# A change to a kernel

A Trainium2 kernel in raw Bass. Each change is traced through the code before it is run; then its result is given, and at the end why.

## The inputs

From the reference program:

~~~python
D_MODEL = 1024
BATCH = 1
SEQ = 2048
DEPTH = 2
DEC_BATCH = 8
DEC_SEQ = 1
PAST_LEN = 4096
PAGE_SIZE = 128
A_WIDTH = D_MODEL // 2
A_GROUPS = 4
A_GROUP_DIM = A_WIDTH // A_GROUPS
CHUNK = 128
B_WIDTH = D_MODEL // 2
B_BLOCKS = 8
B_BLOCK_DIM = B_WIDTH // B_BLOCKS
CONV_W = 4
LRU_C = 8.0
C_HEADS = 16
C_HEAD_DIM = D_MODEL // C_HEADS
C_WIDTH = C_HEADS * C_HEAD_DIM
Q_BLOCK = 128
ATTN_SCALE = C_HEAD_DIM ** -0.5
IN0 = 3 * A_WIDTH + 2 * B_WIDTH
IN1 = 4 * C_WIDTH + C_HEADS
EPS = 1e-6
kernel_name = "hybrid_gmlp_rglru_fox_step"
_drawn_inputs = setup_inputs
def setup_inputs(seed: int = 0) -> dict:
    key = jax.random.key(seed)
    ks = jax.random.split(key, 32)
    n_pages = PAST_LEN // PAGE_SIZE
    used = DEC_BATCH * n_pages
    n_pool = used + max(1, used // 4)
    nrm = lambda k, shape, scale: jax.random.normal(k, shape, jnp.float32) * scale
    page_table = jax.random.permutation(ks[0], n_pool)[:used].reshape(DEC_BATCH, n_pages).astype(jnp.int32)
    a0 = jax.random.uniform(ks[1], (B_WIDTH,), jnp.float32, 0.9, 0.999)
    return {
        "x_prompt": nrm(ks[2], (BATCH, SEQ, D_MODEL), 1.0),
        "x_sample": nrm(ks[3], (DEC_BATCH, DEC_SEQ, D_MODEL), 1.0),
        "state_lru_conv": nrm(ks[4], (DEC_BATCH, CONV_W - 1, B_WIDTH), 1.0),
        "state_lru_h": nrm(ks[5], (DEC_BATCH, B_WIDTH), 0.5),
        "cache_k": nrm(ks[6], (n_pool, PAGE_SIZE, C_HEADS, C_HEAD_DIM), 1.0),
        "cache_v": nrm(ks[7], (n_pool, PAGE_SIZE, C_HEADS, C_HEAD_DIM), 1.0),
        "cache_logf": jax.nn.log_sigmoid(3.0 + nrm(ks[8], (n_pool, PAGE_SIZE, C_HEADS), 1.0)),
        "page_table": page_table,
        "norm0_g": 1.0 + nrm(ks[9], (D_MODEL,), 0.02),
        "w_in0": nrm(ks[10], (D_MODEL, IN0), D_MODEL ** -0.5),
        "gmlp_v_g": 1.0 + nrm(ks[11], (A_GROUPS, A_GROUP_DIM), 0.02),
        "gmlp_w_s": nrm(ks[12], (A_GROUPS, CHUNK, CHUNK), CHUNK ** -0.5),
        "gmlp_b_s": 1.0 + nrm(ks[13], (A_GROUPS, CHUNK), 0.02),
        "lru_conv_w": nrm(ks[14], (CONV_W, B_WIDTH), CONV_W ** -0.5),
        "lru_conv_b": nrm(ks[15], (B_WIDTH,), 0.02),
        "lru_w_r": nrm(ks[16], (B_BLOCKS, B_BLOCK_DIM, B_BLOCK_DIM), B_BLOCK_DIM ** -0.5),
        "lru_b_r": nrm(ks[17], (B_BLOCKS, B_BLOCK_DIM), 0.02),
        "lru_w_i": nrm(ks[18], (B_BLOCKS, B_BLOCK_DIM, B_BLOCK_DIM), B_BLOCK_DIM ** -0.5),
        "lru_b_i": nrm(ks[19], (B_BLOCKS, B_BLOCK_DIM), 0.02),
        "lru_lambda": jnp.log(a0) - jnp.log1p(-a0),
        "w_out0": nrm(ks[20], (A_WIDTH + B_WIDTH, D_MODEL), (A_WIDTH + B_WIDTH) ** -0.5),
        "norm1_g": 1.0 + nrm(ks[21], (D_MODEL,), 0.02),
        "w_in1": nrm(ks[22], (D_MODEL, IN1), D_MODEL ** -0.5),
        "fox_b_f": 3.0 + nrm(ks[23], (C_HEADS,), 0.1),
        "q_norm_g": 1.0 + nrm(ks[24], (C_HEAD_DIM,), 0.02),
        "k_norm_g": 1.0 + nrm(ks[25], (C_HEAD_DIM,), 0.02),
        "w_out1": nrm(ks[26], (C_WIDTH, D_MODEL), C_WIDTH ** -0.5),
    }
def setup_inputs(seed=0):
    import zlib
    import numpy as np
    out = dict(_drawn_inputs(seed))
    spreads = {}
    factors = {'gmlp_v_g': 2.724,
     'gmlp_b_s': 8.0,
     'lru_b_r': 8.0,
     'lru_b_i': 6.424,
     'norm1_g': 2.727,
     'q_norm_g': 8.0,
     'k_norm_g': 2.872}
    for name, (base, spread) in spreads.items():
        noise = np.random.default_rng([zlib.crc32(name.encode()), seed]).standard_normal(out[name].shape)
        drawn = base * np.exp(spread * noise) if base else spread * noise
        out[name] = __import__('jax').numpy.asarray(drawn.astype(out[name].dtype))
    for name, factor in factors.items():
        out[name] = (out[name] * factor).astype(out[name].dtype)
    return out
~~~

## The kernel

This version passes the check below. Parts that the changes do not touch are left out, as marked.

~~~python
import concourse.bass as bass
from concourse import mybir
from contextlib import ExitStack
F32 = mybir.dt.float32
F32R = mybir.dt.float32r
U32 = mybir.dt.uint32
I32 = mybir.dt.int32
ACT = mybir.ActivationFunctionType
ALU = mybir.AluOpType
AX = mybir.AxisListType
ds = bass.ds
P = 128
# ... lines 13 to 17 left out
        _, s.T, s.D = a["x_prompt"].shape
        s.B = a["x_sample"].shape[0]
        s.KB = s.D // P
        s.AW = s.D // 2
        s.G = s.AW // P
        s.H, s.HD = a["cache_k"].shape[2], a["cache_k"].shape[3]
        s.POOL = a["cache_k"].shape[0]
        s.PG = a["page_table"].shape[1]
        s.NT = s.T // P
        s.TS = s.T + s.B
# ... lines 28 to 37 left out
class Stage:
    def __init__(s, nc, ctx, name):
        s.nc, s.ctx, s.name, s.used = nc, ctx, name, []
        ctx.callback(s.end)
    def end(s):
        if s.used:
            s.nc.clear_and_free_semaphores(s.used)
            s.nc.all_engine_barrier()
    def sb(s, n, shape, dt=F32):
        return s.ctx.enter_context(s.nc.sbuf_tensor(f"{s.name}_{n}", shape, dt))
    def ps(s, n, shape):
        return s.ctx.enter_context(s.nc.psum_tensor(f"{s.name}_{n}", shape, F32))
    def sem(s, n):
        s.used.append(s.nc.alloc_semaphore(name=f"{s.name}_{n}"))
        return s.used[-1]
    def sems(s, names):
        return [s.sem(n) for n in names.split()]
# ... lines 55 to 63 left out
def split3(nc, out, lhs, rhs, k, nk):
    nc.tensor.matmul(out, lhs[0], rhs[0], start=(k == 0), stop=False)
    nc.tensor.matmul(out, lhs[0], rhs[1], start=False, stop=False)
    return nc.tensor.matmul(out, lhs[1], rhs[0], start=False, stop=(k == nk - 1))
def setup(nc, z, a, C):
    with ExitStack() as ctx:
        S = Stage(nc, ctx, "su")
# ... lines 71 to 76 left out
        ps = S.ps("ps", [P, 3, 512])
# ... lines 78 to 93 left out
        block = ctx.enter_context(nc.Block())
        @block.sync
        def _(sp):
            for dst, src in loads:
                sp.dma_start(dst, src).then_inc(loaded, 16)
            sp.wait_ge(loaded, 16 * len(loads))
        @block.gpsimd
        def _(pool):
            fills = [(C.ident, 0.0), (C.pairsum, 0.0), (C.onescol, 1.0), (C.eps, EPS)]
            for t, v in fills:
                nc.gpsimd.memset(t[:], v).then_inc(filled, 1)
            pool.wait_ge(filled, len(fills))
            nc.gpsimd.affine_select(out=C.ident[:], in_=C.ident[:], compare_op=ALU.not_equal, fill=1.0, base=0,
                                    pattern=[[-1, P]], channel_multiplier=1).then_inc(picked, 1)
            for x in range(2):
                pool.wait_ge(picked, 1 + x)
                nc.gpsimd.memset(C.pairsum[x * z.HD:(x + 1) * z.HD, x * z.HD:(x + 1) * z.HD], 1.0).then_inc(picked, 1)
            pool.wait_ge(picked, 3)
            pool.wait_ge(copied, 1)
            nc.gpsimd.affine_select(out=C.wst[:], in_=C.wst[:], compare_op=ALU.is_ge, fill=0.0, base=0,
                                    pattern=[[0, z.G], [1, P]], channel_multiplier=-1).then_inc(wmask, 1)
            pool.wait_ge(wmask, 1)
        @block.tensor
        def _(pe):
            pe.wait_ge(loaded, 16 * len(loads))
            pe.wait_ge(picked, 1)
            for g in range(z.G):
                nc.tensor.transpose(ps[:, 0, g * P:(g + 1) * P], ws[:, g, :], C.ident[:])
            for g in range(z.G):
                nc.tensor.transpose(ps[:, 1, g * 3 * z.B:(g + 1) * 3 * z.B], st[:, g * P:(g + 1) * P],
                                    C.ident[0:3 * z.B, 0:3 * z.B])
            for g in range(z.G):
                last = nc.tensor.transpose(ps[:, 2, g * z.B:(g + 1) * z.B], sh[:, g * P:(g + 1) * P],
                                           C.ident[0:z.B, 0:z.B])
            last.then_inc(turned, 1)
        @block.scalar
        def _(act):
            act.wait_ge(loaded, 16 * len(loads))
            nc.scalar.activation(t1[:], lam[:], ACT.Abs).then_inc(lnd, 1)
            act.wait_ge(lnd, 1)
            nc.scalar.activation(t1[:], t1[:], ACT.Exp, scale=-1.0).then_inc(lnd, 1)
            act.wait_ge(lnd, 2)
            nc.scalar.activation(t1[:], t1[:], ACT.Ln, bias=1.0).then_inc(lnd, 1)
        @block.vector
        def _(dve):
            dve.wait_ge(turned, 1)
            nc.vector.tensor_copy(C.wst[:].rearrange("p g t -> p (g t)"), ps[:, 0, 0:z.G * P]).then_inc(copied, 1)
            nc.vector.tensor_copy(C.stc[:].rearrange("p g r -> p (g r)"), ps[:, 1, 0:z.G * 3 * z.B]).then_inc(dv, 1)
            nc.vector.tensor_copy(C.h0[:].rearrange("p g b -> p (g b)"), ps[:, 2, 0:z.G * z.B]).then_inc(dv, 1)
            dve.wait_ge(loaded, 16 * len(loads))
            dve.wait_ge(picked, 1)
            for g in range(z.G):
                nc.vector.tensor_scalar(C.w00[:, g, :], C.ident[0:z.B, 0:z.B], w00[:, g:g + 1], None,
                                        ALU.mult).then_inc(dv, 1)
            nc.vector.tensor_scalar(C.qg[:], C.qg[:], z.HD ** -0.5, None, ALU.mult).then_inc(dv, 1)
            dve.wait_ge(lnd, 3)
            nc.vector.tensor_scalar(C.lsc[:], lam[:], -1.0, 0.0, ALU.mult, ALU.max).then_inc(dv, 1)
            dve.wait_ge(dv, 4 + z.G)
            nc.vector.tensor_tensor(C.lsc[:], C.lsc[:], t1[:], ALU.add).then_inc(dv, 1)
            dve.wait_ge(dv, 5 + z.G)
            nc.vector.tensor_scalar(C.lsc[:], C.lsc[:], -LRU_C, None, ALU.mult).then_inc(dv, 1)
            dve.wait_ge(dv, 6 + z.G)
def tiles_stage(nc, z, C, name, x_of, norm_g=None, xh=None, xl=None, mix=None, w_out=None, x_out=None, lsum=None):
    with ExitStack() as ctx:
        S = Stage(nc, ctx, name)
        proj, norm = mix is not None, norm_g is not None
        xt = S.sb("x", [P, 2, z.D])
        x_in = S.sems("x_in0 x_in1")
        (x1d, sqd, stdd, rcd, xnd, trd, hid, lod, prd, mxd, rbd, rl, padded) = S.sems(
            "x1 squared std rstd xn turned hi lo product mixed spread rl padded")
        w_in, m_in, l_in = S.sem("w_in"), S.sems("m_in0 m_in1"), S.sem("l_in")
        x_st = S.sems("x_st0 x_st1")
        g_in, exd = S.sems("g_in expanded")
# ... lines 167 to 172 left out
        if proj:
            wo = S.sb("wo", [P, z.KB, z.D])
            mt = S.sb("mt", [P, 2, z.KB, P])
            pp = S.ps("pp", [P, 2, z.D])
        if lsum is not None:
            md = S.sb("md", [P, 2, z.KB, P])
            ls = S.sb("ls", [z.H, z.TS])
            expand = S.sb("expand", [z.H, z.D])
            rb = S.ps("rb", [P, 2, z.KB, P])
        block = ctx.enter_context(nc.Block())
# ... lines 183 to 192 left out
        def _(sp):
# ... lines 194 to 211 left out
            def store(n, s, rows, col):
                sp.wait_ge(x1d, n + 1)
                sp.dma_start(x_out(col, rows), xt[0:rows, s, :]).then_inc(x_st[s], 16)
# ... lines 215 to 231 left out
        def _(act):
            def hi(n, s, rows, col):
                act.wait_ge(trd, n + 1)
                nc.scalar.activation(xh[:, :, ds(col, rows)], tp[:, s, :, 0:rows], ACT.Copy).then_inc(hid, 1)
            def step(n, s, rows, col, first):
                if proj:
                    act.wait_ge(x1d, n + 1)
                else:
                    act.wait_ge(x_in[s], 8 * (n - s) + 16)
                nc.scalar.activation(sq[0:rows], xt[0:rows, s, :], ACT.Square,
                                     accum_out=st[0:rows, s, 0:1]).then_inc(sqd, 1)
                act.wait_ge(sqd, n + 1)
                nc.scalar.activation(st[0:rows, s, 1:2], st[0:rows, s, 0:1], ACT.Sqrt, scale=1.0 / z.D,
                                     bias=C.eps[0:rows]).then_inc(stdd, 1)
                if first is not True:
                    hi(n - 1, 1 - s, P, col - P)
            if norm:
                steps(act, step)
                hi(z.NT, 0, z.B, z.T)
        @block.gpsimd
        def _(pool):
            if norm and z.TP > z.TS:
                nc.gpsimd.memset(xh[:, :, z.TS:z.TP].bitcast(F32), 0.0).then_inc(padded, 1)
                nc.gpsimd.memset(xl[:, :, z.TS:z.TP].bitcast(F32), 0.0).then_inc(padded, 1)
                pool.wait_ge(padded, 2)
            if lsum is not None:
                nc.gpsimd.memset(expand[:], 1.0).then_inc(exd, 1)
                pool.wait_ge(exd, 1)
                nc.gpsimd.affine_select(out=expand[:], in_=expand[:], compare_op=ALU.is_ge, fill=0.0, base=0,
                                        pattern=[[1, z.D]], channel_multiplier=-z.HD).then_inc(exd, 1)
                pool.wait_ge(exd, 2)
                nc.gpsimd.affine_select(out=expand[:], in_=expand[:], compare_op=ALU.is_ge, fill=0.0, base=z.HD - 1,
                                        pattern=[[-1, z.D]], channel_multiplier=z.HD).then_inc(exd, 1)
        @block.vector
        def _(dve):
# ... lines 267 to 270 left out
            def divide(n, s, rows, first):
                dve.wait_ge(rbd, n + 1)
                dve.wait_ge(m_in[s], 8 * (n - s) + 16)
                if first is None:
                    dve.wait_ge(prd, n - 1)
                nc.vector.tensor_tensor(md[:, s, :, 0:rows], mt[:, s, :, 0:rows], rb[:, s, :, 0:rows],
                                        ALU.mult).then_inc(mxd, 1)
# ... lines 278 to 304 left out
        def _(pe):
# ... lines 306 to 313 left out
            def spread(n, s, rows, col, first):
# ... lines 315 to 320 left out
            def product(n, s, rows, first):
                if lsum is not None:
                    pe.wait_ge(mxd, n + 1)
                else:
                    pe.wait_ge(m_in[s], 8 * (n - s) + 16)
                if first is None:
                    pe.wait_ge(x1d, n - 1)
                for half in range(z.D // 512):
                    cols = slice(half * 512, half * 512 + 512)
                    for k in range(z.KB):
                        last = nc.tensor.matmul(pp[0:rows, s, cols], lhs[:, s, k, 0:rows], wo[:, k, cols],
                                                start=(k == 0), stop=(k == z.KB - 1))
                last.then_inc(prd, 1)
# ... lines 334 to 366 left out
def layer0(nc, z, a, C, xh, xl, mixed, out):
    TILES = 5
    cols = [z.AW, 0, 2 * z.AW, 3 * z.AW, 4 * z.AW]
    wslot = [j % 2 for j in range(TILES)]
    T, TS, TP, CW, NCH = z.T, z.TS, z.TP, z.CW, z.NCH
    WW = TP + z.TAPS - 1
    with ExitStack() as ctx:
        S = Stage(nc, ctx, "l0")
        raw = S.sb("raw", [P, z.KB, P])
        wh = S.sb("wh", [P, 2, z.KB, P], F32R)
        wl = S.sb("wl", [P, 2, z.KB, P], F32R)
# ... lines 378 to 384 left out
        rows = S.sb("rows", [z.TAPS - 1 + z.B, 2, z.AW])
# ... lines 386 to 392 left out
        block = ctx.enter_context(nc.Block())
        @block.sync
        def _(sp):
            def chunk(g):
                for j in range(TILES):
                    wait_apart(sp, lo, TILES * g + j, wz, 2)
                    sp.dma_start(raw[:], a["w_in0"][:, ds(cols[j] + P * g, P)].rearrange("(k p) n -> p k n", p=P)).then_inc(raw_in, 16)
                    if j == 0:
                        sp.wait_ge(wz, 2)
                        sp.wait_ge(gated, 2 * NCH * g)
                        for x in range(2):
                            d = slice(64 * x, 64 * x + 64)
                            sp.dma_start(wr[d, d], a["lru_w_r"][ds(2 * g + x, 1)].rearrange("o i j -> (o i) j")).then_inc(wg_in, 16)
                            sp.dma_start(wi[d, d], a["lru_w_i"][ds(2 * g + x, 1)].rearrange("o i j -> (o i) j")).then_inc(wg_in, 16)
            each(sp, z.G, chunk)
        @block.gpsimd
        def _(pool):
            nc.gpsimd.memset(wr[:], 0.0).then_inc(wz, 1)
            nc.gpsimd.memset(wi[:], 0.0).then_inc(wz, 1)
            K = z.TAPS - 1
            pool.dma_start(out["lru_conv_sample"][:, 0:K - 1, :], a["state_lru_conv"][:, 1:K, :]).then_inc(kst, 16)
            def chunk(g):
                wait_apart(pool, vready, 2 * g + 2, wz, 2)
                pool.dma_start(out["gmlp_v_sample"][:, 0, ds(P * g, P)], vs[:]).then_inc(vst, 16)
                wait_apart(pool, amix, QT * g + QT, wz, 2)
                pool.dma_start(mixed[ds(P * g, P), 0:TS], W[1][:, 0:TS]).then_inc(ast, 16)
                wait_apart(pool, bready, g + 1, wz, 2)
                pool.dma_start(mixed[ds(z.AW + P * g, P), 0:TS], W[1][:, 0:TS]).then_inc(bst, 16)
            each(pool, z.G, chunk)
            pool.wait_ge(kcopy, 2)
            pool.dma_start(out["lru_conv_prompt"][0], rows[0:K, 0, :]).then_inc(kst, 16)
            pool.dma_start(out["lru_conv_sample"][:, K - 1, :], rows[K:K + z.B, 0, :]).then_inc(kst, 16)
            pool.dma_start(out["lru_h_prompt"], rows[K - 1:K, 1, :]).then_inc(kst, 16)
            pool.dma_start(out["lru_h_sample"], rows[K:K + z.B, 1, :]).then_inc(kst, 16)
            pool.wait_ge(kst, 16 * 5)
            pool.wait_ge(vst, 16 * z.G)
            pool.wait_ge(ast, 16 * z.G)
            pool.wait_ge(bst, 16 * z.G)
        @block.tensor
        def _(pe):
# ... lines 433 to 441 left out
            def chunk(g):
# ... lines 443 to 446 left out
                for q in range(QT):
                    if q >= 2:
                        pe.wait_ge(vcopy, QT * g + q - 1)
                    for t in range(4 if q < z.NQ else 1):
                        n = P if q < z.NQ else z.B
                        col = (4 * q + t) * P
# ... lines 453 to 456 left out
                for q in range(QT):
# ... lines 458 to 460 left out
                    if q < z.NQ:
                        for t in range(4):
                            col = (4 * q + t) * P
# ... lines 464 to 633 left out
def project1(nc, z, a, C, xh, xl, D, out):
    T, TS, TP, CW, NCH, B = z.T, z.TS, z.TP, z.CW, z.NCH, z.B
    QT = z.NQ + 1
    with ExitStack() as ctx:
        S = Stage(nc, ctx, "p1")
        raw = S.sb("raw", [P, z.KB, P])
        wh = S.sb("wh", [P, 2, z.KB, P], F32R)
        wl = S.sb("wl", [P, 2, z.KB, P], F32R)
# ... lines 642 to 645 left out
        rows = S.sb("rows", [P, 2, 4, P])
# ... lines 647 to 654 left out
        cols = [0, z.D, 2 * z.D, 3 * z.D]
        block = ctx.enter_context(nc.Block())
# ... lines 657 to 714 left out
        def _(pe):
# ... lines 716 to 735 left out
            def turn_quad(src, q, bank, done):
                for t in range(4 if q < z.NQ else 1):
                    n = P if q < z.NQ else B
                    col = (4 * q + t) * P
# ... lines 740 to 774 left out
            nc.tensor.transpose(px[2][0:B, 0:z.H], A[0:z.H, T:TS], C.ident[0:z.H, 0:z.H]).then_inc(fturn, 1)
        @block.scalar
        def _(act):
            def split_hi(p, j):
# ... lines 779 to 781 left out
                nc.scalar.activation(wh[:, j % 2], raw[:], ACT.Copy).then_inc(hi, 1)
            def v_rows(p, c):
                for q in range(2 * QT * c // NCH, min(QT, 2 * QT * (c + 1) // NCH)):
# ... lines 785 to 787 left out
                    if q < z.NQ:
                        act.wait_ge(rst[q % 2], 16 * (z.NQ * p + q // 2))
                        nc.scalar.activation(rows[:, q % 2].rearrange("p t n -> p (t n)"), px[q % 2][:], ACT.Copy).then_inc(vrcopy, 1)
                    else:
                        nc.scalar.activation(srow[:, 2], px[q % 2][0:B, 0:P], ACT.Copy).then_inc(vrcopy, 1)
            def evacuate(p, j, dst, func, squares=None, after=lambda c: None):
                for c in range(NCH):
                    cs = slice(c * CW, (c + 1) * CW)
# ... lines 796 to 799 left out
                    nc.scalar.activation(dst[:, cs], pb[c][:, 0:CW], func).then_inc(evac, 1)
                    after(c)
            def root(p, x):
                for c in range(NCH):
                    act.wait_ge(ssum, 2 * NCH * p + x * NCH + c + 1)
                    nc.scalar.activation(R[x][:, c * CW:(c + 1) * CW], px[c % 3][:, 0:CW], ACT.Sqrt, scale=1.0 / z.HD,
                                         bias=C.eps[:]).then_inc(rooted, 1)
            def pair(p, last=False):
# ... lines 808 to 811 left out
                evacuate(p, 0, A, ACT.Copy, R[0])
                split_hi(p, 2)
                act.wait_ge(lst, 32 * p)
                evacuate(p, 1, Bk, ACT.Copy, R[1])
# ... lines 816 to 819 left out
                nc.scalar.activation(Hh[:].bitcast(F32R), A[:], ACT.Copy).then_inc(hidone, 1)
# ... lines 821 to 823 left out
                evacuate(p, 2, A, ACT.Copy)
# ... lines 825 to 831 left out
                nc.scalar.activation(Hh[:].bitcast(F32R), Bk[:], ACT.Copy).then_inc(hidone, 1)
# ... lines 833 to 835 left out
            N = z.PAIRS
            split_hi(N, 0)
            act.wait_ge(rcopy, NK * N)
            act.wait_ge(vrcopy, QT * N)
            act.wait_ge(hst, 32 * N)
            for c in range(NCH):
                act.wait_ge(proj, 4 * N * NCH + c + 1)
# ... lines 843 to 849 left out
        @block.vector
        def _(dve):
            def split_lo(p, j):
                dve.wait_ge(hi, 4 * p + j + 1)
                nc.vector.tensor_tensor(wl[:, j % 2], raw[:], wh[:, j % 2].bitcast(F32), ALU.subtract).then_inc(lo, 1)
            def normalise(p, x, t, g):
                dve.wait_ge(rooted, 2 * NCH * p + (x + 1) * NCH)
                nc.vector.reciprocal(R[x][:], R[x][:]).then_inc(recd, 1)
                dve.wait_ge(recd, 2 * p + x + 1)
                dve.wait_ge(evac, (4 * p + x + 1) * NCH)
                nc.vector.scalar_tensor_tensor(out=t[:], in0=t[:], scalar=g[:], in1=R[x][:], op0=ALU.mult,
                                               op1=ALU.mult).then_inc(normed, 1)
            def low_part(p, x, t):
                dve.wait_ge(hidone, 2 * p + x + 1)
                dve.wait_ge(normed, 2 * p + x + 1)
                nc.vector.tensor_tensor(R[x][:].bitcast(F32R), t[:], Hh[:], ALU.subtract).then_inc(lodone, 1)
# ... lines 866 to 890 left out
            N = z.PAIRS
            dve.wait_ge(lo, 4 * N)
            nc.vector.memset(raw[:, :, z.H:P], 0.0).then_inc(padw, 1)
            dve.wait_ge(padw, 1)
            split_lo(N, 0)
            dve.wait_ge(gst, 16 * N)
            nc.vector.memset(R[0][0:z.H, 0:T], 1.0).then_inc(fdve, 1)
            dve.wait_ge(fact, NCH + 3)
            nc.vector.scalar_tensor_tensor(out=A[0:z.H], in0=A[0:z.H], scalar=0.0, in1=Hh[0:z.H], op0=ALU.min,
                                           op1=ALU.subtract).then_inc(fdve, 1)
            dve.wait_ge(fdve, 2)
            dve.wait_ge(lst, 32 * N)
            nc.vector.tensor_tensor_scan(Bk[0:z.H, 0:T], R[0][0:z.H, 0:T], A[0:z.H, 0:T], 0.0, ALU.mult, ALU.add).then_inc(fdve, 1)
            dve.wait_ge(fdve, 3)
            nc.vector.tensor_scalar(R[1][0:z.H, 0:T].bitcast(F32R), Bk[0:z.H, 0:T], -1.0, None, ALU.mult).then_inc(fdve, 1)
            dve.wait_ge(fturn, 3)
            dve.wait_ge(rst0, 16 * z.NQ * N)
            dve.wait_ge(srst, 48 * N)
            nc.vector.tensor_copy(rows[:, 0].rearrange("p t n -> p (t n)")[:, 0:z.NT * z.H], px[0][:, 0:z.NT * z.H]).then_inc(fcopy, 1)
            nc.vector.tensor_scalar(C.nckt[:].rearrange("p t h -> p (t h)"), px[1][:, 0:z.NT * z.H], -1.0, None, ALU.mult).then_inc(fcopy, 1)
            nc.vector.tensor_copy(srow[:, 0, 0:z.H], px[2][0:B, 0:z.H]).then_inc(fcopy, 1)
            dve.wait_ge(fcopy, 3)
def past(nc, z, a, C, out):
    with ExitStack() as ctx:
        S = Stage(nc, ctx, "pa")
# ... lines 916 to 923 left out
        pl = S.ps("pl", [P, 512])
        pt = [S.ps(f"pt{x}", [P, 512]) for x in range(2)]
        idx_in, l_in, new_in, made, totd, latm, dv, turned, copied, scand = S.sems("idx_in l_in new_in made tot later dv turned copied scanned")
        block = ctx.enter_context(nc.Block())
        @block.sync
        def _(sp):
            for n in range(NG):
                sp.dma_start(idx[:, n:n + 1], a["page_table"][n * z.SB:(n + 1) * z.SB, :].rearrange("b g -> (b g)")
                             .rearrange("(q o) -> q o", o=1)).then_inc(idx_in, 16)
            sp.dma_start(lnew[:], out["logf_sample"].rearrange("b o h -> o (b h)")).then_inc(new_in, 16)
        @block.gpsimd
        def _(pool):
            nc.gpsimd.memset(ones[:], 1.0).then_inc(made, 1)
            nc.gpsimd.memset(later[:], 1.0).then_inc(made, 1)
            nc.gpsimd.memset(C.decay[:, :, :, z.PG:z.PX], NEG).then_inc(made, 1)
            pool.wait_ge(made, 3)
            nc.gpsimd.affine_select(out=later[:], in_=later[:], compare_op=ALU.is_gt, fill=0.0, base=0,
                                    pattern=[[-1, z.GP]], channel_multiplier=1).then_inc(made, 1)
            pool.wait_ge(made, 4)
            lv = later[:].rearrange("q (b g) -> q b g", g=z.PG)
            nc.gpsimd.affine_select(out=lv, in_=lv, compare_op=ALU.is_ge, fill=0.0, base=z.PG - 1,
                                    pattern=[[z.PG, z.SB], [0, z.PG]], channel_multiplier=-1).then_inc(made, 1)
            pool.wait_ge(idx_in, 16 * NG)
            for n in range(NG):
                pool.indirect_dma_start(out=L[:, n, :], out_offset=None, in_=a["cache_logf"].rearrange("n p h -> n (p h)"),
                                        in_offset=bass.IndirectOffsetOnAxis(ap=idx[:, n:n + 1].bitcast(U32), axis=0)).then_inc(l_in, 16)
            pool.wait_ge(l_in, 16 * NG)
        @block.tensor
        def _(pe):
            pe.wait_ge(made, 5)
            for n in range(NG):
                pe.wait_ge(totd, n + 1)
                nc.tensor.matmul(pl[0:z.GP, n * z.H:(n + 1) * z.H], later[:], tot[:, n, :], start=True, stop=True).then_inc(latm, 1)
            m = 0
            for n in range(NG):
                pe.wait_ge(dv, 3 * n + 3)
                for h4 in range(0, z.H, 4):
                    if m >= 2:
                        pe.wait_ge(copied, m - 1)
                    for h in range(4):
                        last = nc.tensor.transpose(pt[m % 2][:, h * z.GP:(h + 1) * z.GP], cum[:, n, h4 + h, :], C.ident[0:z.GP, 0:z.GP])
                    last.then_inc(turned, 1)
                    m += 1
        @block.vector
        def _(dve):
            dve.wait_ge(made, 1)
            dve.wait_ge(l_in, 16 * NG)
            for n in range(NG):
                lv = L[:, n, :].rearrange("q (t h) -> q t h", h=z.H)
                for h in range(z.H):
                    last = nc.vector.tensor_tensor_scan(cum[:, n, h, :], ones[:], lv[:, :, h], 0.0, ALU.mult, ALU.add)
# ... lines 975 to 977 left out
            for n in range(NG):
                dve.wait_ge(latm, NG)
                dve.wait_ge(totd, n + 1)
                nc.vector.tensor_tensor(tot[:, n, :], tot[:, n, :], pl[0:z.GP, n * z.H:(n + 1) * z.H], ALU.add).then_inc(dv, 1)
                dve.wait_ge(dv, 3 * n + 1)
                nc.vector.tensor_scalar(cum[:, n], cum[:, n], -1.0, None, ALU.mult).then_inc(dv, 1)
                dve.wait_ge(dv, 3 * n + 2)
                nc.vector.tensor_tensor(cum[:, n], cum[:, n], tot[:, n, :].rearrange("q (h o) -> q h o", o=1).broadcast_to([z.GP, z.H, P]),
                                        ALU.add).then_inc(dv, 1)
# ... lines 987 to 995 left out
            nc.vector.tensor_scalar(C.decay[0:1, :, :, z.PG:z.PX].rearrange("p b h o -> p (b h o)"), lnew[:], -1.0, None,
                                    ALU.mult).then_inc(copied, 1)
            dve.wait_ge(copied, m + 1)
def attention(nc, z, a, C, D, out):
    T, TS, B, H, HD, PG, PX = z.T, z.TS, z.B, z.H, z.HD, z.PG, z.PX
    NC = T // 512
    HR = HD + 1
# ... lines 1003 to 1007 left out
    with ExitStack() as ctx:
        S = Stage(nc, ctx, "at")
# ... lines 1010 to 1013 left out
        KM = [S.sb(f"km_{s}", [HR, T], F32R) for s in range(2)]
        V = [S.sb(f"v_{s}", [P, z.NT, HR]) for s in range(2)]
        SG = [S.sb(f"sg_{s}", [HD, T]) for s in range(2)]
# ... lines 1017 to 1035 left out
        rl = S.sb("rl", [P, 2])
        headmask = S.sb("headmask", [P, z.D])
        cm = S.sb("cm", [P, z.D])
        atts = S.sb("atts", [P, z.KB, B])
        sgs = S.sb("sgs", [P, z.KB, B])
        ones = S.sb("ones", [H, B])
        MX = [S.ps(f"mx{x}", [P, 512]) for x in range(2)]
        ST = [S.ps(f"st{x}", [P, 512]) for x in range(2)]
        O = S.ps("o", [P, 512])
        MR = S.ps("mr", [1, 512])
        CV = S.ps("cv", [P, 2, 512])
        (mdone, mread, mnd, mrd, rowd, qk, ex, pv, oed, oea, onesd, pt_in, knew_in, vnew_in, qb_in, kred, sdd,
         smaxd, sall, ssub, sexp, ssum, sl4, slmm, srcp, vdone, vmask, vatt, vcopy, made, masked, sgs_in, fin, fst, sl1, rlw, dvm, sdiag, sspread, smhd) = S.sems(
            "max_product max_read max_neg max_turned max_row scores weights summed left_dve left_act ones_set table_in knew_in vnew_in"
            " qb_in k_reduced decayed smax sall ssub sexp ssum sl4 slsum srcp vpages vmasked vatt vcopied made masked sgs_in final fstored sl1 rl_bounded masks_rounded sdiag sspread smhd")
        ld = S.sems("head_in0 head_in1")
        ogst = S.sems("out_stored0 out_stored1")
        kmul = S.sems("k_times_q_pool k_times_q_dve")
        k_in = S.sems("k_in0 k_in1 k_in2 k_in3")
        v_in = S.sems("v_in0 v_in1")
# ... lines 1056 to 1110 left out
        block = ctx.enter_context(nc.Block())
        def head_load(eng, h, s, x):
            hs = ds(HD * h, HD)
            dst, src = ((Q2[s][0:HD], D.qh[hs, :]), (KM[s][0:HD], D.kh[hs, :]), (KM[s][HD:HR], D.nck[ds(h, 1), :]),
                        (K1[s][0:HD], D.kh[hs, :]), (K1[s][HD:P], D.kh[hs, :]), (Q1[s][0:HD], D.qh[hs, :]),
                        (Q1[s][HD:P], D.ql[hs, :]), (K2[s][0:HD], D.kl[hs, :]), (SG[s][:], D.sg[hs, 0:T]),
                        (V[s][:, :, 0:HD], out["v_prompt"][0, :, ds(h, 1), :].rearrange("(t r) o d -> r t (o d)", r=P)))[x]
            eng.dma_start(dst.bitcast(F32), src).then_inc(ld[s], 16)
        def times_query(eng, ops, i, g):
# ... lines 1120 to 1125 left out
            ops.tensor_tensor(kp[:, g % 4], kp[:, g % 4], qb[:], ALU.mult).then_inc(kmul[g % 2], 1)
# ... lines 1127 to 1133 left out
        @block.sync
        def _(sp):
            def page(dst, cache, n):
                r = sp.value_load(pt[0:1, ds(n, 1)], min_val=0, max_val=z.POOL - 1)
                return sp.dma_start(dst, cache[ds(r, 1)].rearrange("o p h d -> p (o h d)"))
            def query(b):
                sp.dma_start(qb[:], D.qs[ds(b, 1), :].rearrange("o d -> (o d)").partition_broadcast(P)).then_inc(qb_in, 16)
            def run(i, seq, first, last):
                for w in seq:
# ... lines 1143 to 1152 left out
                    elif w[0] == "KR":
# ... lines 1154 to 1157 left out
                        if g == PG - 4:
                            sp.dma_start(kp[0:1, 0, :], out["k_sample"][ds(i, 1)].rearrange("o t h d -> (o t) (h d)")).then_inc(knew_in, 16)
# ... lines 1160 to 1171 left out
            def values(b, r, end):
# ... lines 1173 to 1177 left out
                elif r == VG - 2:
                    sp.dma_start(vp[0:1, 0, 0, :], out["v_sample"][ds(b, 1)].rearrange("o t h d -> (o t) (h d)")).then_inc(vnew_in, 16)
# ... lines 1180 to 1198 left out
            sp.dma_start(sgs[:], D.sg[:, T:TS].rearrange("(k p) b -> p k b", p=P)).then_inc(sgs_in, 16)
            sp.wait_ge(fin, 2)
            sp.dma_start(D.att[:, T:TS].rearrange("(k p) b -> p k b", p=P), atts[:]).then_inc(fst, 16)
            sp.dma_start(D.lsum[:, T:TS], ones[:]).then_inc(fst, 16)
            sp.wait_ge(fst, 32)
        @block.gpsimd
        def _(pool):
            nc.gpsimd.memset(sw[:], 0.0).then_inc(made, 1)
            for s in range(2):
                nc.gpsimd.memset(V[s][:, :, HD:HR], 1.0).then_inc(made, 1)
# ... lines 1209 to 1213 left out
            nc.gpsimd.affine_select(out=maskf[:], in_=maskf[:], compare_op=ALU.is_ge, fill=NEG, base=0,
                                    pattern=[[-1, P]], channel_multiplier=1).then_inc(masked, 1)
            for base, mult, off in ((0, 1, 0), (HD - 1, -1, 0)):
                for x in range(4):
                    pool.wait_ge(masked, (3 if mult == 1 else 7) + x)
                    hm = headmask[32 * x:32 * x + 32, :]
                    nc.gpsimd.affine_select(out=hm, in_=hm, compare_op=ALU.is_ge, fill=0.0, base=base,
                                            pattern=[[mult, z.D]], channel_multiplier=-mult * HD).then_inc(masked, 1)
            pool.wait_ge(masked, 11)
            for s in range(2):
                nc.gpsimd.memset(K2[s][HD:HR].bitcast(F32), 1.0).then_inc(made, 1)
                nc.gpsimd.memset(Q2[s][HD:HR].bitcast(F32), 1.0).then_inc(onesd, 1)
            pool.wait_ge(made, 7)
            pool.wait_ge(onesd, 2)
            def run(i, seq, first):
                pages = 0
                for w in seq:
# ... lines 1231 to 1233 left out
                    elif w[0] == "OE":
# ... lines 1235 to 1237 left out
                        pool.dma_start(D.att[ds(HD * h, HD), 512 * c:512 * c + 512], og[s][0:HD]).then_inc(ogst[s], 16)
                        wait_apart(pool, oea, 2 * NC * i + u + 1, made, 7)
                        pool.dma_start(D.lsum[ds(h, 1), 512 * c:512 * c + 512], og[s][HD:HR]).then_inc(ogst[s], 16)
                    elif w[0] == "LD" and w[2] == 0:
                        s = w[1]
                        if not (first and s == 0):
                            wait_apart(pool, kmul[0], KX[0] * i + pages, made, 7)
                            wait_apart(pool, pv, NS * i + s * (NS // 2), made, 7)
                            nc.gpsimd.memset(Q2[1 - s][HD:HR].bitcast(F32), 1.0).then_inc(onesd, 1)
# ... lines 1247 to 1251 left out
        @block.tensor
        def _(pe):
            def run(i, seq, first):
                for w in seq:
# ... lines 1256 to 1278 left out
                    elif w[0] == "QK":
# ... lines 1280 to 1286 left out
                        ks = slice(kb * P, (kb + 1) * P)
# ... lines 1288 to 1312 left out
                    elif w[0] in ("VG", "VN"):
# ... lines 1314 to 1321 left out
                        for half in range(z.D // 512):
                            for g in range(4 if w[0] == "VG" else 1):
                                src = vp[:, r % 2, g]
                                last = nc.tensor.matmul(CV[32 * g:32 * g + 32, half, :], sw[:, 4 * r + g, :],
                                                        src[:, 512 * half:512 * half + 512], start=(r == 0),
                                                        stop=(r == (PG // 4 if g == 0 else PG // 4 - 1)))
                        last.then_inc(vdone, 1)
                    elif w[0] == "VA":
                        pe.wait_ge(vmask, i)
                        for k in range(z.KB):
# ... lines 1332 to 1337 left out
        @block.scalar
        def _(act):
            def run(i, seq, first):
                for w in seq:
                    if w[0] == "QK":
# ... lines 1343 to 1346 left out
                        nc.scalar.activation(W[n % 3][:, 0:wd], ST[n % 2][:, 0:wd], ACT.Exp,
                                             bias=C.nckt[:, kb, ds(2 * i + u // NC, 1)]).then_inc(ex, 1)
                    elif w[0] == "MR":
# ... lines 1350 to 1352 left out
                        nc.scalar.activation(Q2[s][HD:HR, 512 * c:512 * c + 512], MR[0:1, :], ACT.Copy).then_inc(rowd, 1)
                    elif w[0] == "OE":
# ... lines 1355 to 1357 left out
                        nc.scalar.activation(og[u % 2][HD:HR, :], O[HD:HR, :], ACT.Copy).then_inc(oea, 1)
# ... lines 1359 to 1371 left out
        @block.vector
        def _(dve):
            def run(i, seq, first):
                for w in seq:
# ... lines 1376 to 1384 left out
                    elif w[0] == "OE":
# ... lines 1386 to 1389 left out
                        nc.vector.tensor_tensor(og[u % 2][0:HD, :], O[0:HD, :], SG[s][:, 512 * c:512 * c + 512], ALU.mult).then_inc(oed, 1)
                    elif w[0] == "KM" and w[1] % 2 == 1:
                        times_query(dve, nc.vector, i, w[1])
                    elif w[0] == "KR":
                        g = w[1]
                        dve.wait_ge(kmul[g % 2], KX[g % 2] * i + g // 2 + 1)
                        nc.vector.tensor_reduce(sc[:, :, g], kp[:, g % 4].rearrange("p (h d) -> p h d", d=HD), AX.X, ALU.add).then_inc(kred, 1)
                    elif w[0] == "SD":
# ... lines 1398 to 1400 left out
                        nc.vector.tensor_tensor(sd[:], sc[:], C.decay[:, ds(i, 1)].rearrange("p o h g -> p (o h) g"), ALU.add).then_inc(sdd, 1)
# ... lines 1402 to 1404 left out
                    elif w[0] == "SB":
# ... lines 1406 to 1408 left out
                        nc.vector.tensor_scalar(smd[:], C.ident[0:H, 0:H], smh[:], None, ALU.mult).then_inc(sdiag, 1)
                    elif w[0] == "SS":
                        dve.wait_ge(sspread, i)
                        nc.vector.tensor_tensor(sd[:], sd[:], CV[:, 1, 0:H].rearrange("p (h o) -> p h o", o=1).broadcast_to([P, H, PX]),
                                                ALU.subtract).then_inc(ssub, 1)
# ... lines 1414 to 1418 left out
                    elif w[0] == "SR":
                        dve.wait_ge(slmm, i)
                        nc.vector.tensor_scalar(rl[:, 0:1], CV[:, 0, 0:1], 1e-30, None, ALU.max).then_inc(rlw, 1)
                        dve.wait_ge(rlw, i)
                        nc.vector.reciprocal(rl[:, 1:2], rl[:, 0:1]).then_inc(srcp, 1)
                    elif w[0] == "VM":
                        dve.wait_ge(vdone, VI * i)
                        nc.vector.scalar_tensor_tensor(out=cm[:], in0=CV[:].rearrange("p a b -> p (a b)"), scalar=rl[:, 1:2],
                                                       in1=headmask[:], op0=ALU.mult, op1=ALU.mult).then_inc(vmask, 1)
                    elif w[0] == "VC":
                        dve.wait_ge(vatt, i)
                        nc.vector.tensor_copy(atts[:, :, ds(i - 1, 1)].rearrange("p k o -> p (k o)"), CV[:, 0, 0:z.KB]).then_inc(vcopy, 1)
            dve.wait_ge(masked, 3)
            nc.vector.tensor_copy(maskr[:], maskf[:]).then_inc(dvm, 1)
            nc.vector.tensor_copy(identr[:], C.ident[:]).then_inc(dvm, 1)
            dve.wait_ge(masked, 11)
            iterations(dve, run)
            run(B, tail, False)
# ... lines 1437 to 1442 stand in the diff
    z = Shapes(a)
    C, D = Names(), Names()
    def dram(n, shape, dt=F32):
        return nc.dram_tensor(n, shape, dt, kind="Internal").ap()
    D.mixed = dram("mixed", (z.D, z.TS))
    D.x1 = dram("x1", (z.TS, z.D))
    D.qh, D.ql, D.kh, D.kl = (dram(n, (z.D, z.T)) for n in ("qh", "ql", "kh", "kl"))
    D.sg = dram("sg", (z.D, z.TS))
    D.qs = dram("qs", (z.B, z.D))
    D.nck = dram("nck", (z.H, z.T))
    D.att = dram("att", (z.D, z.TS))
    D.lsum = dram("lsum", (z.H, z.TS))
    def x0_of(col, rows):
# ... lines 1456 to 1463 stand in the diff
        C.onescol = S.sb("onescol", [P, 1])
        C.eps = S.sb("eps", [P, 1])
        C.qg, C.kg = S.sb("qg", [P, 1]), S.sb("kg", [P, 1])
        C.bf = S.sb("bf", [z.H, 1])
        C.nckt = S.sb("nckt", [P, z.NT, z.H])
        with ExitStack() as both:
            S = Stage(nc, both, "x")
            C.pairsum = S.sb("pairsum", [P, P])
            xh = S.sb("xh", [P, z.KB, z.TP], F32R)
            xl = S.sb("xl", [P, z.KB, z.TP], F32R)
            with ExitStack() as first:
                S = Stage(nc, first, "c0")
                C.gv, C.bs = S.sb("gv", [P, z.AW]), S.sb("bs", [P, z.AW])
                C.wst = S.sb("wst", [P, z.G, P])
                C.w00 = S.sb("w00", [z.B, z.G, z.B])
                C.convw, C.convb = S.sb("convw", [P, z.G, z.TAPS]), S.sb("convb", [P, z.G])
                C.br, C.bi, C.lsc = S.sb("br", [P, z.G]), S.sb("bi", [P, z.G]), S.sb("lsc", [P, z.G])
                C.stc = S.sb("stc", [P, z.G, 3 * z.B])
                C.h0 = S.sb("h0", [P, z.G, z.B])
                setup(nc, z, a, C)
                tiles_stage(nc, z, C, "n0", x0_of, norm_g=a["norm0_g"], xh=xh, xl=xl)
                layer0(nc, z, a, C, xh, xl, D.mixed, out)
            tiles_stage(nc, z, C, "o0", x0_of, norm_g=a["norm1_g"], xh=xh, xl=xl, mix=D.mixed, w_out=a["w_out0"], x_out=x1_of)
            project1(nc, z, a, C, xh, xl, D, out)
        with ExitStack() as second:
            S = Stage(nc, second, "c1")
# ... lines 1490 to 1496 stand in the diff
    from concourse import mybir as _mybir
    from concourse.bass_utils import run_bass_kernel_spmd as _run
    nc = _bacc.Bacc("TRN2", target_bir_lowering=False, num_devices=1)
    arrays, a, out = {}, {}, {}
    for name, value in inputs.items():
        v = _np.ascontiguousarray(value)
        arrays[f"in_{name}_dram"] = v
        a[name] = nc.dram_tensor(f"in_{name}_dram", v.shape, _mybir.dt.from_np(v.dtype), kind="ExternalInput").ap()
    (_, T, D), B = inputs["x_prompt"].shape, inputs["x_sample"].shape[0]
    K, W = inputs["state_lru_conv"].shape[1:]
    H, HD = inputs["cache_k"].shape[2:]
    shapes = [("y_prompt", (1, T, D)), ("y_sample", (B, 1, D)), ("lru_conv_prompt", (1, K, W)), ("lru_h_prompt", (1, W)),
              ("k_prompt", (1, T, H, HD)), ("v_prompt", (1, T, H, HD)), ("logf_prompt", (1, T, H)),
              ("gmlp_v_sample", (B, 1, W)), ("lru_conv_sample", (B, K, W)), ("lru_h_sample", (B, W)),
              ("k_sample", (B, 1, H, HD)), ("v_sample", (B, 1, H, HD)), ("logf_sample", (B, 1, H))]
    for name, shape in shapes:
        out[name] = nc.dram_tensor(f"out_{name}_dram", shape, _mybir.dt.float32, kind="ExternalOutput").ap()
    with nc.allow_non_contiguous_dma(reason="small parameters by feature"):
# ... lines 1515 to 1517 left out
~~~

## The check

Each version is built for the chip and then run in the instruction-level simulator with its race detector on. The run must end, and the outputs must be finite and agree with the reference within bounds. A version can fail by a data race, a semaphore race, a deadlock, NaN or inf, wrong values, a read of memory that it has not written, or a refusal by the build. The simulator fills memory that was never written with NaN and refuses most reads of bytes that still belong to an earlier tile.

## Change 1, to the kernel above

~~~diff
--- before.py
+++ after.py
@@ -1437,6 +1437,157 @@
             dve.wait_ge(sgs_in, 16)
             dve.wait_ge(vcopy, B)
             nc.vector.tensor_tensor(atts[:], atts[:], sgs[:], ALU.mult).then_inc(fin, 2)
+def out1(nc, z, a, C, D, out):
+    TILES = [(n, P, n * P) for n in range(z.NT)] + [(z.NT, z.B, z.T)]
+    N = len(TILES)
+    HALF = z.D // 512
+    with ExitStack() as ctx:
+        S = Stage(nc, ctx, "o1")
+        raw = S.sb("raw", [P, z.KB, z.D])
+        wh, wl = S.sb("wh", [P, z.KB, z.D], F32R), S.sb("wl", [P, z.KB, z.D], F32R)
+        mt = S.sb("mt", [P, 3, z.KB, P])
+        md = S.sb("md", [P, 2, z.KB, P])
+        mh, ml = S.sb("mh", [P, 2, z.KB, P], F32R), S.sb("ml", [P, 2, z.KB, P], F32R)
+        xt = S.sb("x", [P, 3, z.D])
+        ls, rl = S.sb("ls", [z.H, z.TS]), S.sb("rl", [z.H, z.TS])
+        expand = S.sb("expand", [z.H, z.D])
+        pp = S.ps("pp", [P, 2, z.D])
+        rb = S.ps("rb", [P, 2, z.KB, P])
+        (l_in, w_in, w_hi, w_lo, exd, recd, spread, divided, m_hi, m_lo, prd, added) = S.sems(
+            "lsum_in weight_in weight_hi weight_lo expanded lsum_inverted spread divided mixed_hi mixed_lo product added")
+        m_in, x_in, y_st = S.sems("m_in0 m_in1 m_in2"), S.sems("x_in0 x_in1 x_in2"), S.sems("y_st0 y_st1 y_st2")
+        block = ctx.enter_context(nc.Block())
+        @block.sync
+        def _(sp):
+            def load_mixed(n, rows, col):
+                if n >= 3:
+                    sp.wait_ge(divided, n - 2)
+                sp.dma_start(mt[:, n % 3, :, 0:rows],
+                             D.att[:, ds(col, rows)].rearrange("(k p) t -> p k t", p=P)).then_inc(m_in[n % 3], 16)
+            def load_x(n, rows, col):
+                if n >= 3:
+                    sp.wait_ge(y_st[n % 3], 16 * (n // 3))
+                sp.dma_start(xt[0:rows, n % 3, :], D.x1[ds(col, rows), :]).then_inc(x_in[n % 3], 16)
+            def store(n, rows, col):
+                sp.wait_ge(added, n + 1)
+                dst = out["y_prompt"][0, ds(col, rows), :] if rows == P else out["y_sample"][:, 0, :]
+                sp.dma_start(dst, xt[0:rows, n % 3, :]).then_inc(y_st[n % 3], 16)
+            sp.dma_start(ls[:], D.lsum).then_inc(l_in, 16)
+            load_mixed(*TILES[0])
+            for half in range(HALF):
+                cols = slice(512 * half, 512 * half + 512)
+                for k in range(z.KB):
+                    sp.dma_start(raw[:, k, cols], a["w_out1"][k * P:(k + 1) * P, cols]).then_inc(w_in, 16)
+                if half == 0:
+                    load_mixed(*TILES[1])
+            load_x(*TILES[0])
+            load_x(*TILES[1])
+            load_mixed(*TILES[2])
+            for n in range(N):
+                if n + 3 < N:
+                    load_mixed(*TILES[n + 3])
+                if n + 2 < N:
+                    load_x(*TILES[n + 2])
+                store(*TILES[n])
+            for s in range(3):
+                sp.wait_ge(y_st[s], 16 * len(range(s, N, 3)))
+        @block.gpsimd
+        def _(pool):
+            nc.gpsimd.memset(expand[:], 1.0).then_inc(exd, 1)
+            pool.wait_ge(exd, 1)
+            nc.gpsimd.affine_select(out=expand[:], in_=expand[:], compare_op=ALU.is_ge, fill=0.0, base=0,
+                                    pattern=[[1, z.D]], channel_multiplier=-z.HD).then_inc(exd, 1)
+            pool.wait_ge(exd, 2)
+            nc.gpsimd.affine_select(out=expand[:], in_=expand[:], compare_op=ALU.is_ge, fill=0.0, base=z.HD - 1,
+                                    pattern=[[-1, z.D]], channel_multiplier=z.HD).then_inc(exd, 1)
+        @block.scalar
+        def _(act):
+            def mixed_hi(n, rows):
+                act.wait_ge(divided, n + 1)
+                if n >= 2:
+                    act.wait_ge(prd, n - 1)
+                nc.scalar.activation(mh[:, n % 2, :, 0:rows], md[:, n % 2, :, 0:rows], ACT.Copy).then_inc(m_hi, 1)
+            m = 0
+            for half in range(HALF):
+                cols = slice(512 * half, 512 * half + 512)
+                for k in range(z.KB):
+                    if m == 2:
+                        mixed_hi(0, P)
+                    m += 1
+                    act.wait_ge(w_in, 16 * m)
+                    nc.scalar.activation(wh[:, k, cols], raw[:, k, cols], ACT.Copy).then_inc(w_hi, 1)
+            for n, rows, col in TILES[1:]:
+                mixed_hi(n, rows)
+        @block.vector
+        def _(dve):
+            def invert(n, rows, col):
+                nc.vector.reciprocal(rl[:, ds(col, rows)], ls[:, ds(col, rows)]).then_inc(recd, 1)
+            def divide(n, rows):
+                dve.wait_ge(spread, n + 1)
+                dve.wait_ge(m_in[n % 3], 16 * (n // 3 + 1))
+                if n >= 2:
+                    dve.wait_ge(m_lo, n - 1)
+                nc.vector.tensor_tensor(md[:, n % 2, :, 0:rows], mt[:, n % 3, :, 0:rows], rb[:, n % 2, :, 0:rows],
+                                        ALU.mult).then_inc(divided, 1)
+            def mixed_lo(n, rows):
+                dve.wait_ge(m_hi, n + 1)
+                if n >= 2:
+                    dve.wait_ge(prd, n - 1)
+                nc.vector.tensor_tensor(ml[:, n % 2, :, 0:rows], md[:, n % 2, :, 0:rows],
+                                        mh[:, n % 2, :, 0:rows].bitcast(F32), ALU.subtract).then_inc(m_lo, 1)
+            def add(n, rows):
+                dve.wait_ge(prd, n + 1)
+                dve.wait_ge(x_in[n % 3], 16 * (n // 3 + 1))
+                nc.vector.tensor_tensor(xt[0:rows, n % 3, :], xt[0:rows, n % 3, :], pp[0:rows, n % 2, :], ALU.add).then_inc(added, 1)
+            dve.wait_ge(l_in, 16)
+            invert(*TILES[0])
+            invert(*TILES[1])
+            divide(0, P)
+            m = 0
+            for half in range(HALF):
+                cols = slice(512 * half, 512 * half + 512)
+                for k in range(z.KB):
+                    if m == 3:
+                        mixed_lo(0, P)
+                    m += 1
+                    dve.wait_ge(w_hi, m)
+                    nc.vector.tensor_tensor(wl[:, k, cols], raw[:, k, cols], wh[:, k, cols].bitcast(F32), ALU.subtract).then_inc(w_lo, 1)
+            for n, rows, col in TILES:
+                if n + 2 < N:
+                    invert(*TILES[n + 2])
+                if n + 1 < N:
+                    divide(n + 1, TILES[n + 1][1])
+                    mixed_lo(n + 1, TILES[n + 1][1])
+                add(n, rows)
+        @block.tensor
+        def _(pe):
+            def turn_out(n, rows, col):
+                pe.wait_ge(recd, n + 1)
+                if n >= 2:
+                    pe.wait_ge(divided, n - 1)
+                for k in range(z.KB):
+                    last = nc.tensor.matmul(rb[:, n % 2, k, 0:rows], expand[:, k * P:(k + 1) * P], rl[:, ds(col, rows)],
+                                            start=True, stop=True)
+                last.then_inc(spread, 1)
+            def product(n, rows):
+                pe.wait_ge(m_lo, n + 1)
+                if n >= 2:
+                    pe.wait_ge(added, n - 1)
+                s = n % 2
+                for half in range(HALF):
+                    cols = slice(512 * half, 512 * half + 512)
+                    for k in range(z.KB):
+                        if n == 0:
+                            pe.wait_ge(w_lo, z.KB * half + k + 1)
+                        last = split3(nc, pp[0:rows, s, cols], (mh[:, s, k, 0:rows], ml[:, s, k, 0:rows]),
+                                      (wh[:, k, cols], wl[:, k, cols]), k, z.KB)
+                last.then_inc(prd, 1)
+            pe.wait_ge(exd, 3)
+            turn_out(*TILES[0])
+            for n, rows, col in TILES:
+                if n + 1 < N:
+                    turn_out(*TILES[n + 1])
+                product(n, rows)
 class Names:
     pass
 def hybrid_step(nc, a, out):
@@ -1456,8 +1607,6 @@
         return a["x_prompt"][0, ds(col, rows), :] if rows == P else a["x_sample"][:, 0, :]
     def x1_of(col, rows):
         return D.x1[ds(col, rows), :]
-    def y_of(col, rows):
-        return out["y_prompt"][0, ds(col, rows), :] if rows == P else out["y_sample"][:, 0, :]
     with ExitStack() as common:
         S = Stage(nc, common, "c")
         C.ident = S.sb("ident", [P, P])
@@ -1490,7 +1639,7 @@
             C.decay = S.sb("decay", [P, z.B, z.H, z.PX])
             past(nc, z, a, C, out)
             attention(nc, z, a, C, D, out)
-        tiles_stage(nc, z, C, "o1", x1_of, mix=D.att, w_out=a["w_out1"], x_out=y_of, lsum=D.lsum)
+        out1(nc, z, a, C, D, out)
 def kernel(**inputs):
     import numpy as _np
     import concourse.bacc as _bacc
~~~

### Trace

**Step 1. The diff, hunk by hunk.**
- Hunk 1 adds `out1`. SBUF: `raw`, `wh`, `wl`, `mt` (3 slots), `md`, `mh`, `ml` (2 slots each), `xt` (3 slots), `ls`, `rl`, `expand`. PSUM: `pp`, `rb`. It has 12 single semaphores, three triples (`m_in`, `x_in`, `y_st`), and bodies for sync, gpsimd, scalar, vector and tensor.
- Hunk 2 removes `y_of`.
- Hunk 3 replaces the `tiles_stage(... "o1" ...)` call with `out1(nc, z, a, C, D, out)`.

**Step 2. Space.** D = 1024, KB = 8, T = 2048, B = 8, TS = 2056, NT = 16, N = 17, HALF = 2. Per partition, `raw`, `wh` and `wl` take 32 KiB each, 96 in all. `mt` is 12, `md`, `mh` and `ml` are 24 together, `xt` is 12, `ls` and `rl` about 16.1, and `expand` 4. The sum is about 164 KiB. What stays live from `common` is small (`ident` 512 B, `nckt` 1 KiB and similar). This is far below the roughly 208 KiB usable. In PSUM `pp` is 8 KiB (4 banks) and `rb` is 8 KiB (4 banks), which is exactly eight banks; no other PSUM tensor is printed at the common level.

**Step 3. Are `ls`, `mt` and `xt` fed from written DRAM?** `D.att` and `D.lsum` for columns below T are stored by the gpsimd "OE" branch, and columns T to TS by `sp.dma_start(D.att[:, T:TS]...` and `sp.dma_start(D.lsum[:, T:TS], ones[:])`. `D.x1` was written by stage "o0" through `x1_of`. Each earlier stage ends in `s.nc.all_engine_barrier()`. The same DRAM names served the removed call, so no name changes.

**Step 4. `expand` and the reciprocal.** gpsimd does a memset, waits `exd` 1, selects, waits 2, selects to 3; PE opens with `pe.wait_ge(exd, 3)`. `invert` follows `dve.wait_ge(l_in, 16)`, one DMA on its own semaphore. `turn_out(n)` waits `recd` at n+1, and `invert` calls run in order 0, 1, then n+2. Columns of `rl` are disjoint between tiles. No hazard here.

**Step 5. The `rb` banks.** Slot 0 is two banks and slot 1 two others. `turn_out(n)` for n ≥ 2 waits `divided` at n-1, so `divide(n-2)`, the reader of that slot, has finished. Each k is a single `start=True, stop=True` matmul. Clearing bits in a shared bank leaves the data of earlier k intact, since nothing accumulates. While DVE reads slot 0, PE writes slot 1, in different banks.

**Step 6. The `pp` banks.** `product(n)` waits `added` at n-1, so `add(n-2)` is done. `split3` at k=0 starts, later ones accumulate; each half is its own bank. `add` reads `pp[0:rows, n % 2, :]` across two banks while PE is in the other slot. One PSUM input and one SBUF input is legal for VectorE.

**Step 7. `md`, `mh`, `ml` reuse.** `divide(2)` waits `m_lo` 1, meaning `mixed_lo(0)` has read `md` slot 0; that itself waited `m_hi` 1, so ACT's read is done too. `mixed_hi(2)` waits `divided` 3 and `prd` 1, so product 0 has released `mh` slot 0; product 0 waited `m_lo` 1, so DVE's read of `mh` is also past. `mixed_lo(2)` waits `m_hi` 3 and `prd` 1. At the last tile n=16, rows are 8 and the waits are `m_hi` 17 and `prd` 15. All are ordered. The F32R tiles are written by ACT Copy and a DVE subtract with F32R output, and the stationary operand has 8 columns in the last tile; the Trainium skill does not say that such a width is forbidden.

**Step 8. Can the engines deadlock at the start?** ACT: `w_hi` 1, 2, then `mixed_hi(0)` needing `divided` 1, then the rest. DVE: inverts, `divide(0)` needing `spread` 1, weights m = 0, 1, 2 needing `w_hi` 1 to 3, then `mixed_lo(0)` needing `m_hi` 1. ACT's third weight comes after `mixed_hi(0)`, which DVE has already served. PE: `turn_out(0)`, `turn_out(1)`, `product(0)` needing `m_lo` 1 and `w_lo` rising to 16. DVE then does `divide(1)`, `mixed_lo(1)`, `add(0)`. Round n=1 has `divide(2)` needing `spread` 3, issued by PE after `product(0)`. `product(2)` needs `added` 1, already past. No cycle appears.

**Step 9. SP's loads and stores.** `load_mixed(3)` waits `divided` 1, `load_x(3)` waits `y_st[0]` 16 in trip 1, after `store(0)` in trip 0. Does `m_in[0]` ever have two loads in flight? Load 3 is issued only after `divide(0)`, which waited `m_in[0]` 16. Likewise `x_in[0]` load 3 follows store 0, which follows `add(0)` and its wait. Final `y_st` waits are 96, 96, 80 for 6, 6, 5 tiles. Each in-flight slot has its own semaphore.

**Step 10. The weights: does `w_in` keep that property?** SP issues `sp.dma_start(raw[:, k, cols], ...).then_inc(w_in, 16)` sixteen times, with no wait between any two. The only other thing between them is `load_mixed(*TILES[1])`, which has no wait for n=1. So up to sixteen DMAs are in flight, all raising `w_in`. ACT waits `act.wait_ge(w_in, 16 * m)` for m = 1 to 16 and after each reads `raw[:, k, cols]` of DMA m-1.

Take m = 1: the threshold is 16. Each DMA covers 128 partitions and spreads over 16 SDMA engines, each adding 1. If DMA 0 has landed on ten engines and DMA 1 already on six, `w_in` reads 16 while six engines' partitions of `raw[:, 0, 0:512]` are unwritten. The Trainium skill's DMA page states this case: two DMAs in flight on one semaphore let the wait for an early one pass on the later one's increments, and it asks for one semaphore per in-flight slot. Being issued on one SP queue does not help, because completion is not FIFO per issuing engine.

Only the m = 16 wait, at 256, needs every increment. The other fifteen can each be met by different sets of increments. No other line orders ACT behind a particular weight DMA.

**Step 11. The neighbours of that wait.** The printed waits `sp.wait_ge(loaded, 16 * len(loads))`, `pool.wait_ge(l_in, 16 * NG)` and `pool.wait_ge(kst, 16 * 5)` on shared DMA semaphores in the kept code ask for the total. How `tiles_stage` waited on its own `w_in` is left out. DVE's later read of `raw` goes through `w_hi` and inherits the same weakness. The other semaphores, `w_hi` and `w_lo`, are raised by one engine in order.

**Step 12. The removed part.** `y_of` had one printed user, the removed call; `store` selects the same destinations. `lsum` support in `tiles_stage` becomes unused, which is harmless.

**Step 13. Weighing.** The slot rotations, banks, space and start-up order hold. The one fault is the partial-count wait on `w_in`, present on every run as a wait that different increments can meet; the read of `raw` behind it is the possible data race that would follow. The wait is reached first, at m = 1 on ACT, before any product. The forecast is that the race detector reports a semaphore race there. The remaining doubt is whether the detector regards DMAs on one SP queue as ordered.

Verdict before the run: it fails with a semaphore race (chance of passing: 12 in 100).

### Result

The version failed with a semaphore race.

~~~text
SemaphoreRace: Activation (I-15920) waits for semaphore $101 o1_weight_in >= 16, which can be met by SP (I-15796) (incremented it to 16) and also by SP (I-15805) (incremented it to 144): on hardware the wait may pass after either.
~~~

## Trying a fix

Step 10 found this fault. Activation's wait `w_in` >= 16 is its m = 1 wait. SP's I-15796, reaching 16, is weight DMA 0; SP's I-15805, reaching 144 = 9 * 16, is the ninth, first of half 1. One semaphore per slice separates them and keeps the overlap.

~~~diff
--- before.py
+++ after.py
@@ -1454,6 +1454,7 @@
         pp = S.ps("pp", [P, 2, z.D])
         rb = S.ps("rb", [P, 2, z.KB, P])
-        (l_in, w_in, w_hi, w_lo, exd, recd, spread, divided, m_hi, m_lo, prd, added) = S.sems(
-            "lsum_in weight_in weight_hi weight_lo expanded lsum_inverted spread divided mixed_hi mixed_lo product added")
+        (l_in, w_hi, w_lo, exd, recd, spread, divided, m_hi, m_lo, prd, added) = S.sems(
+            "lsum_in weight_hi weight_lo expanded lsum_inverted spread divided mixed_hi mixed_lo product added")
+        w_in = [S.sem(f"weight_in{x}") for x in range(HALF * z.KB)]
         m_in, x_in, y_st = S.sems("m_in0 m_in1 m_in2"), S.sems("x_in0 x_in1 x_in2"), S.sems("y_st0 y_st1 y_st2")
         block = ctx.enter_context(nc.Block())
@@ -1478,5 +1479,5 @@
                 cols = slice(512 * half, 512 * half + 512)
                 for k in range(z.KB):
-                    sp.dma_start(raw[:, k, cols], a["w_out1"][k * P:(k + 1) * P, cols]).then_inc(w_in, 16)
+                    sp.dma_start(raw[:, k, cols], a["w_out1"][k * P:(k + 1) * P, cols]).then_inc(w_in[z.KB * half + k], 16)
                 if half == 0:
                     load_mixed(*TILES[1])
@@ -1515,5 +1516,5 @@
                         mixed_hi(0, P)
                     m += 1
-                    act.wait_ge(w_in, 16 * m)
+                    act.wait_ge(w_in[m - 1], 16)
                     nc.scalar.activation(wh[:, k, cols], raw[:, k, cols], ACT.Copy).then_inc(w_hi, 1)
             for n, rows, col in TILES[1:]:
~~~

Each weight semaphore now receives one DMA's 16 increments, so its wait at 16 needs them all, and index m - 1 matches `z.KB * half + k`. The stage holds 36 semaphores instead of 21, below the more than 40 of `attention`, which frees its own first. `m_in`, `x_in` and `y_st` are recycled only after waits on their earlier counts. The remaining risk is a second fault that the first one hid, in numbers or in left-out lines. Chance of passing: 90 in 100.

The patched version passed the check.

The run confirms that one semaphore per weight load satisfies the check, and no second fault showed; the patched version was not run on a chip. The patch cures the fault: each of ACT's sixteen waits needs one whole load. It adds no order among the loads and keeps ACT's work on early slices beside later loads. It costs fifteen more semaphores.

## Why change 1 failed

The rule is in the Trainium skill's DMA page: a DMA's increment arrives in parts from up to 16 engines, completion is not FIFO per issuing engine, and each in-flight slot needs its own semaphore.

`out1` is new, so nothing protected these lines before; how the replaced `tiles_stage` waited on its own `w_in` is left out. A run on a chip could read stale weights: the page reports stale partitions on trn2 from this pattern. For this kernel that is not run.

The trace in hindsight. Step 10 decided it: it names the semaphore, the first threshold and the remedy. Recounted: about 164 KiB of SBUF, eight PSUM banks, final `y_st` values 96, 96 and 80, and a full weight count of 256.

The doubt in step 13, whether the detector treats loads on one SP queue as ordered, is settled for the pair in the message: it does not accept them as ordered for this wait. Why it names the ninth load rather than the second is not shown. The patched version's pass shows that the slot rotations and start-up order of steps 5 to 9 satisfy the check. Steps 3 and 11 leaned partly on stages with left-out lines. The data race that step 13 called possible was not reported; the patched version removes its cause.

To carry over. When a change streams several DMAs onto one semaphore and a consumer waits for 16, 32, 48 in turn, check whether more than one is in flight; if so, a wait is sound only when its count takes in every DMA whose increments may arrive before it passes and that is not ordered after the increments that it counts. For a piece consumed earlier, its own semaphore is a cure, and so is ordering the later DMAs after the wait or after the increments that it counts.
